# A change to a kernel

A Trainium2 kernel in Tile. Each change is traced through the code before it is run; then its result is given, and at the end why.

## The inputs

From the reference program:

~~~python
D_MODEL = 1024
BATCH = 1
SEQ = 256
DEPTH = 2
GRID_W = 64
CTX_LEN = 256
N_MIXERS = 2
N_A = (DEPTH + 1) // 2
N_B = DEPTH // 2
N_MOD = 9
D_FF = 2816
CONV_DIM = D_MODEL
CONV_W = 3
MLA_HEADS = 8
QK_NOPE = 128
QK_ROPE = 64
QK_HEAD = QK_NOPE + QK_ROPE
V_HEAD = 128
Q_LORA = 256
KV_LORA = 128
ROPE_BASE = 10000.0
QK_SCALE = QK_HEAD ** -0.5
Q_BLOCK = 128
EPS = 1e-6
kernel_name = "hybrid_shortconv_mla_macaron_dit"
_drawn_inputs = setup_inputs
def setup_inputs(seed: int = 0) -> dict:
    key = jax.random.key(seed)
    ks = jax.random.split(key, 24)
    f32 = jnp.float32
    def nrm(k, shape, scale):
        return jax.random.normal(k, shape, f32) * scale
    def gain(k, shape):
        return 1.0 + 0.1 * jax.random.normal(k, shape, f32)
    D = D_MODEL
    return {
        "x": nrm(ks[0], (BATCH, SEQ, D), 1.0),
        "c": nrm(ks[1], (BATCH, D), 1.0),
        "ctx": nrm(ks[2], (BATCH, CTX_LEN, D), 1.0),
        "c_ctx": nrm(ks[3], (D,), 1.0),
        "w_mod": nrm(ks[4], (DEPTH, D, N_MOD * D), 0.5 * D ** -0.5),
        "b_mod": nrm(ks[5], (DEPTH, N_MOD * D), 0.02),
        "g_norm": gain(ks[6], (DEPTH, 3, D)),
        "ffn_w1": nrm(ks[7], (DEPTH, 2, D, D_FF), D ** -0.5),
        "ffn_w3": nrm(ks[8], (DEPTH, 2, D, D_FF), D ** -0.5),
        "ffn_w2": nrm(ks[9], (DEPTH, 2, D_FF, D), D_FF ** -0.5),
        "sc_w_in": nrm(ks[10], (N_A, D, 3 * CONV_DIM), D ** -0.5),
        "sc_conv": nrm(ks[11], (N_A, CONV_W, CONV_DIM), CONV_W ** -0.5),
        "sc_w_out": nrm(ks[12], (N_A, CONV_DIM, D), CONV_DIM ** -0.5),
        "mla_w_a": nrm(ks[13], (N_B, D, Q_LORA + KV_LORA + QK_ROPE), D ** -0.5),
        "mla_g_qa": gain(ks[14], (N_B, Q_LORA)),
        "mla_w_uq": nrm(ks[15], (N_B, Q_LORA, MLA_HEADS * QK_HEAD), Q_LORA ** -0.5),
        "mla_g_kva": gain(ks[16], (N_B, KV_LORA)),
        "mla_w_ukv": nrm(ks[17], (N_B, KV_LORA, MLA_HEADS * (QK_NOPE + V_HEAD)), KV_LORA ** -0.5),
        "mla_g_q": gain(ks[18], (N_B, QK_HEAD)),
        "mla_g_k": gain(ks[19], (N_B, QK_HEAD)),
        "mla_w_o": nrm(ks[20], (N_B, MLA_HEADS * V_HEAD, D), (MLA_HEADS * V_HEAD) ** -0.5),
    }
def setup_inputs(seed=0):
    import zlib
    import numpy as np
    out = dict(_drawn_inputs(seed))
    spreads = {}
    factors = {'ctx': 3.897, 'mla_g_qa': 8.0, 'mla_g_kva': 8.0, 'mla_g_q': 8.0, 'mla_g_k': 8.0}
    for name, (base, spread) in spreads.items():
        noise = np.random.default_rng([zlib.crc32(name.encode()), seed]).standard_normal(out[name].shape)
        drawn = base * np.exp(spread * noise) if base else spread * noise
        out[name] = __import__('jax').numpy.asarray(drawn.astype(out[name].dtype))
    for name, factor in factors.items():
        out[name] = (out[name] * factor).astype(out[name].dtype)
    return out
~~~

## The kernel

This version passes the check below. Parts that the changes do not touch are left out, as marked.

~~~python
from contextlib import ExitStack, contextmanager
import numpy as np
import concourse.bass as bass
import concourse.tile as tile
from concourse import mybir
from concourse._compat import with_exitstack
F32 = mybir.dt.float32
F32R = mybir.dt.float32r
AF = mybir.ActivationFunctionType
ALU = mybir.AluOpType
AX = mybir.AxisListType
P = 128
D = 1024
ND = D // P
NLAT = 256
NCTX = 256
T = NLAT + NCTX
DEPTH = 2
NMOD = 9
DFF = 2816
NF = DFF // P
PARTS = ((0, 7), (7, 14), (14, 22))
GMAX = 8
HEADS = 8
QK_NOPE = 128
QK_ROPE = 64
QK_HEAD = QK_NOPE + QK_ROPE
V_HEAD = 128
Q_LORA = 256
KV_LORA = 128
QK_SCALE = QK_HEAD ** -0.5
KR_N = KV_LORA + QK_ROPE
FIRST_ORDER = """
g0 R0 h00 l00 r0 x0 f0 Y0 h01 l01 R1 Y1 U0 A00
n1 h10 h11 h20 h21 l10 l11 g1 r1 x1 U1 A10 l20 l21 f1 a1 y1 U2 A20 A01
n2 g2 r2 A11 x2 f2 a2 n3 y2 A21 A02 a3 y3
g3 r3 A12 x3 f3 n4 a4 y4 h02 h03 l02 l03 A22 A03 A13 A23 n5 a5 y5 h12 h13 l12 l13 h22 h23 l22 l23 A04
g4 r4 A14 n6 x4 f4 a6 n7 y6 A24 A05 a7 y7 A15 A25 q Z A06 A07 A16 A17 A26 A27
"""
FIRST_MOD = ((0, 1), (1, 1), (2, 2), (4, 2), (6, 2))
MLA_ORDER = """L0 Q01 Q00 Q02 L1 R N0 n0 n1 T1 Q12 T0 Q10 n2 n3 Q11 N1 X1 n4 n5 D0 n6 n7 D1 D2 D3 D4 D5 D6 O0 D7 U K00 L2 L3 K10 T2 T3 V0 X3 K20 K30 O1 V1 V2 V3 H K31 K21 K11 K01"""
FILL = (5, 14, 1, 6, 0)
EPS = 1e-6
GRID_W = 64
ROPE_BASE = 10000.0
LAT = (0, NLAT)
CTX = (NLAT, T)
ALL = (0, T)
V_BMOD = 0
V_GN = V_BMOD + DEPTH * NMOD * ND
V_CONV = V_GN + DEPTH * 3 * ND
V_GQA = V_CONV + 3 * ND
V_GKVA = V_GQA + 2
V_GQN = V_GKVA + 1
V_GKN = V_GQN + 1
V_GQR = V_GKN + 1
V_GKR = V_GQR + 64
V_N = V_GKR + 64
NB = 3
RAWB = 2
MODB = 4
EARLY = ("gh", "gl", None, "gh")
NROW = 16
CP = 32
MOD_US = 8.0
WCOLS = 16 * P
NZ = NLAT + 2
ZCUT = 3
class Kern:
    def __init__(self, ctx, tc, a, out):
        self.ctx, self.tc, self.nc, self.a, self.out = ctx, tc, tc.nc, a, out
        pool = lambda name, bufs=1, **k: ctx.enter_context(tc.tile_pool(name=name, bufs=bufs, **k))
        self.const = pool("const")
        self.big = pool("big")
        self.wp = pool("wp", NB)
        self.rawp = pool("rawp", RAWB)
        self.tmp = pool("tmp", 2)
        self.psum = pool("psum", 8, space=bass.MemoryType.PSUM)
        self.n = 0
    def nm(self, s):
        self.n += 1
        return f"{s}_{self.n}"
    @contextmanager
    def in_order(self):
# ... lines 85 to 90 left out
        for i in traced[at:]:
            if i.engine in prev:
                self.tc.add_manual_dep(
# ... lines 94 to 97 left out
    def mmps(self):
        return self.psum.tile([P, T], F32, tag="mm", name=self.nm("mm"))
    def plan(self):
        a = self.a
        u = []
        def ffn(l, s):
            for i, (f0, f1) in enumerate(PARTS):
                for f in range(f0, f1):
                    u.append((a["w13"][l, s, f], 16 * P))
                for d in range(ND // 2):
                    u.append((a[f"w2_{i}"][l, s, d], 2 * (f1 - f0) * P))
        ffn(0, 0)
        for ch in range(ND):
# ... lines 111 to 130 left out
    def dma_to(self, j):
        while self.dma_pos < min(j, len(self.units)):
            ap, n = self.units[self.dma_pos]
            t = self.rawp.tile([P, WCOLS], F32, tag="raw", name=self.nm("raw"))
            self.nc.sync.dma_start(t[:, :n], ap)
            self.raw[self.dma_pos] = t
            self.dma_pos += 1
    def wslot(self):
        return [self.wp.tile([P, WCOLS], F32R, tag=t, name=self.nm(t)) for t in ("wh", "wl")]
    def conv_unit(self, j, fine=False):
        if j >= len(self.units):
            return
        n = self.units[j][1]
        self.dma_to(j + 1)
        raw = self.raw.pop(j)
        h, l = self.wslot()
        step = n // (4 if fine else 2) // P * P
        for b0 in range(0, n, step):
            b1 = min(b0 + step, n)
            self.nc.scalar.copy(h[:, b0:b1], raw[:, b0:b1])
            self.nc.vector.tensor_tensor(
                l[:, b0:b1], raw[:, b0:b1], h[:, b0:b1].bitcast(F32), ALU.subtract
            )
        self.ready[j] = (h, l)
        if not self.hold:
            self.dma_to(j + 1 + RAWB)
    def take(self):
        i = self.pos
        self.pos += 1
        return (i,) + self.ready.pop(i)
    def done(self, u, fine=False):
        self.conv_unit(u[0] + NB, fine)
    def mm3(self, ps, c, u, b, x, k, start, stop):
        _, wh, wl = u
        xh, xl = x
        o = ps[:, c[0]:c[1]]
        b = slice(b * P, (b + 1) * P)
        mm = self.nc.tensor.matmul
        mm(o, wh[:, b], xh[:, k, c[0]:c[1]], start=start, stop=False)
        mm(o, wl[:, b], xh[:, k, c[0]:c[1]], start=False, stop=False)
        mm(o, wh[:, b], xl[:, k, c[0]:c[1]], start=False, stop=stop)
    def group(self, ps, c, u, b0, x, ks):
        for n, k in enumerate(ks):
            self.mm3(ps, c, u, b0 + k, x, k, n == 0, n == len(ks) - 1)
    def split(self, src, h, l, scale=None):
        if scale is None:
            self.nc.scalar.copy(h, src)
            self.nc.vector.tensor_tensor(l, src, h.bitcast(F32), ALU.subtract)
        else:
            self.nc.scalar.activation(h, src, AF.Copy, scale=scale)
            self.nc.vector.scalar_tensor_tensor(l, src, scale, h.bitcast(F32), ALU.mult, ALU.subtract)
    def mod_setup(self):
        nc = self.nc
        self.mod = self.const.tile([P, DEPTH, NMOD * ND, 2], F32, name="mod")
        self.fin = self.const.tile([P, DEPTH, NMOD * ND, 2], F32, name="fin")
        self.mod_order = []
        for l in range(DEPTH):
            for js in ((0, 1), (2,), (3, 4), (5,), (6, 7), (8,)):
                for c in range(ND):
                    for j in js:
                        self.mod_order.append((l, j, c))
        self.mod_pos = NROW
        self.mod_dma = 0
        self.mod_tiles = {}
        self.credit = 0.0
    def mod_dma_to(self, j):
        while self.mod_dma < min(j, len(self.mod_order)):
            i = self.mod_dma
            if i < 16 and EARLY[i // 4]:
                if i % 4 == 0:
                    self.early = self.big.tile([P, 4, D], F32, tag=EARLY[i // 4], name=self.nm("early"))
                t = self.early[:, i % 4, :]
            else:
                t = self.gp.tile([P, D], F32, tag="wm", name=self.nm("wm"), bufs=MODB)
            self.nc.sync.dma_start(t, self.a["wmod"][i])
            self.mod_tiles[i] = t
            self.mod_dma += 1
    def mod_step(self):
        if self.mod_pos >= len(self.mod_order):
            return
        nc = self.nc
        i = self.mod_pos
        self.mod_pos += 1
        l, j, c = self.mod_order[i]
        m = j * ND + c
        b = self.vec[:, V_BMOD + l * NMOD * ND + m:V_BMOD + l * NMOD * ND + m + 1]
        self.mod_dma_to(i + 1)
        w = self.mod_tiles.pop(i)
        for cond in range(2):
            o = self.mod[:, l, m, cond:cond + 1]
            junk = self.gp.tile([P, D], F32, tag="junk", name=self.nm("junk"), bufs=1)
            ins = nc.vector.tensor_tensor_reduce(
                junk, w, self.crow[:, cond, :], 1.0, 0.0, ALU.mult, ALU.add, o
            )
            self.tc.keep_in_program_order(ins)
        if not self.hold:
            self.mod_dma_to(i + 1 + MODB)
        src, dst = self.mod[:, l, m, :], self.fin[:, l, m, :]
        if j in (1, 4, 7):
            g = V_GN + (l * 3 + j // 3) * ND + c
            nc.vector.tensor_scalar(dst, src, b, 1.0, ALU.add, ALU.add)
            nc.vector.tensor_scalar(dst, dst, self.vec[:, g:g + 1], None, ALU.mult)
        elif j in (2, 8):
            nc.vector.tensor_scalar(dst, src, b, 0.5, ALU.add, ALU.mult)
        else:
            nc.vector.tensor_scalar(dst, src, b, None, ALU.add)
    def mod_rows(self, g):
        nc = self.nc
        c, n = FIRST_MOD[g]
        ws = [self.mod_tiles.pop(i) for i in range(2 * c, 2 * (c + n))]
        pr = self.mmps()
        for k in range(ND):
            for q, w in enumerate(ws):
                nc.tensor.matmul(
                    pr[q * CP:(q + 1) * CP, 0:P], self.cTp[:, k, :], w[:, k * P:(k + 1) * P],
                    start=k == 0, stop=k == ND - 1, tile_position=(0, q * CP))
        self.mrow = pr
    def mod_copy(self, g):
        row = self.gp.tile([P, P], F32, tag="row", name=self.nm("row"), bufs=1)
        m = 2 * CP * FIRST_MOD[g][1]
        self.nc.scalar.copy(row[0:m, :], self.mrow[0:m, 0:P])
        self.mrow = row
    def mod_turn(self, g):
        pc = self.mmps()
        m = 2 * CP * FIRST_MOD[g][1]
        self.nc.tensor.transpose(pc[:, 0:m], self.mrow[0:m, :], self.ident[0:m, 0:m])
        self.mrow = pc
    def mod_fin(self, g):
        nc = self.nc
        c, n = FIRST_MOD[g]
        src = self.mrow[:, 0:2 * CP * n].rearrange("p (c j x) -> p c j x", c=n, j=2)
        for j in (1, 0):
            m = j * ND + c
            v = lambda o: self.vec[:, o:o + n].unsqueeze(2).broadcast_to([P, n, 2])
            dst = self.fin[:, 0, m:m + n, :]
            nc.vector.tensor_tensor(dst, src[:, :, j, 0:2], v(V_BMOD + m), ALU.add)
            if j:
                nc.vector.scalar_tensor_tensor(dst, dst, 1.0, v(V_GN + c), ALU.add, ALU.mult)
    def mod_need(self, l, js):
        need = max(i for i, (a, j, c) in enumerate(self.mod_order) if a == l and j in js)
        while self.mod_pos <= need:
            self.mod_step()
    def f(self, l, j, c, cond):
        return self.fin[:, l, j * ND + c, cond:cond + 1]
    def bg(self, us, quiet=False):
        self.credit += us
        n = 0
        while self.credit >= MOD_US and not quiet and n < 3:
            self.credit -= MOD_US
            self.mod_step()
            n += 1
    def rsqrt(self, ss, n, w, out):
        nc = self.nc
        y = self.tmp.tile([P, T], F32, tag="t0", name=self.nm("ry"))
        m = self.tmp.tile([P, T], F32, tag="t1", name=self.nm("rm"))
        nc.scalar.activation(y[:, :w], ss, AF.Ln, bias=self.eps, scale=1.0 / n)
        nc.scalar.activation(y[:, :w], y[:, :w], AF.Exp, scale=-0.5)
        nc.vector.tensor_scalar(m[:, :w], ss, -0.5 / n, -0.5 * EPS, ALU.mult, ALU.add)
        q = self.tmp.tile([P, T], F32, tag="t2", name=self.nm("rq"), bufs=1)
        nc.vector.tensor_tensor(q[:, :w], y[:, :w], y[:, :w], ALU.mult)
        nc.vector.tensor_tensor(q[:, :w], q[:, :w], m[:, :w], ALU.mult)
        nc.vector.scalar_tensor_tensor(out, q[:, :w], 1.5, y[:, :w], ALU.add, ALU.mult)
    def square_acc(self, d, c):
        nc = self.nc
        sq = self.tmp.tile([P, T], F32, tag="sq", name=self.nm("sq"))
        nc.scalar.activation(sq[:, c[0]:c[1]], self.h[:, d, c[0]:c[1]], AF.Square)
        if d == ND - 1:
            return sq
        if d == 0:
            nc.gpsimd.tensor_copy(self.acc[:, c[0]:c[1]], sq[:, c[0]:c[1]])
        else:
            nc.gpsimd.tensor_tensor(
                self.acc[:, c[0]:c[1]], self.acc[:, c[0]:c[1]], sq[:, c[0]:c[1]], ALU.add
            )
        return sq
    def norm_stats(self, c, sq):
        nc = self.nc
        ss = self.mmps()
        o = ss[:, c[0]:c[1]]
        nc.tensor.matmul(o, self.ones, self.acc[:, c[0]:c[1]], start=True, stop=False)
        nc.tensor.matmul(o, self.ones, sq[:, c[0]:c[1]], start=False, stop=True)
        return ss
    def norm_apply(self, ss, c, l, j0, cond):
        w = c[1] - c[0]
        r = self.tmp.tile([P, T], F32, tag="rstd", name=self.nm("rstd"))
        self.rsqrt(ss[:, c[0]:c[1]], D, w, r[:, :w])
        for k in range(ND):
            self.norm_chunk(r[:, :w], c, l, j0, cond, k)
        return r[:, :w]
    def norm_chunk(self, r, c, l, j0, cond, k, t=None):
        nc = self.nc
        w = c[1] - c[0]
        if t is None:
            t = self.tmp.tile([P, T], F32, tag="t0", name=self.nm("nt"))[:, :w]
            nc.vector.tensor_tensor(t, self.h[:, k, c[0]:c[1]], r, ALU.mult)
        u = self.tmp.tile([P, T], F32, tag="t1", name=self.nm("nu"))[:, :w]
        sh, a = self.f(l, j0, k, cond), self.f(l, j0 + 1, k, cond)
        yh, yl = self.yh[:, k, c[0]:c[1]], self.yl[:, k, c[0]:c[1]]
        nc.scalar.activation(yh, t, AF.Identity, bias=sh, scale=a)
        nc.vector.tensor_scalar(u, t, a, sh, ALU.mult, ALU.add)
        nc.vector.tensor_tensor(yl, u, yh.bitcast(F32), ALU.subtract)
    def new_y(self):
        self.yh = self.big.tile([P, ND, T], F32R, tag="yh", name=self.nm("yh"))
        self.yl = self.big.tile([P, ND, T], F32R, tag="yl", name=self.nm("yl"))
        self.y = (self.yh, self.yl)
    def new_g(self):
        gh = self.big.tile([P, GMAX, T], F32R, tag="gh", name=self.nm("gh"))
        gl = self.big.tile([P, GMAX, T], F32R, tag="gl", name=self.nm("gl"))
        return gh, gl
    def residual(self, ps, d, c, l, j):
        for cond, r in ((0, LAT), (1, CTX)):
            lo, hi = max(c[0], r[0]), min(c[1], r[1])
            if lo < hi:
                hh = self.h[:, d, lo:hi]
                self.nc.vector.scalar_tensor_tensor(
                    hh, ps[:, lo:hi], self.f(l, j, d, cond), hh, ALU.mult, ALU.add
                )
    def out_pair(self, u, x, ks, l, j, nxt, ctx_on):
        nk = len(ks)
        ds = (ND - 2, ND - 1)
        for e, d in enumerate(ds):
            ps = self.mmps()
            self.group(ps, LAT, u, e * nk, x, ks)
            self.residual(ps, d, LAT, l, j)
            sq = self.square_acc(d, LAT)
        self.new_y()
        cps = [self.mmps(), self.mmps()] if ctx_on else []
        steps = [(e, n) for e in range(len(cps)) for n in range(nk)]
        cut = 3 * nk // 4
        for e, n in steps[:cut]:
            self.mm3(cps[e], CTX, u, e * nk + ks[n], x, ks[n], n == 0, n == nk - 1)
        ss = self.norm_stats(LAT, sq)
        for e, n in steps[cut:]:
            self.mm3(cps[e], CTX, u, e * nk + ks[n], x, ks[n], n == 0, n == nk - 1)
        self.tc.keep_in_program_order(
            self.nc.scalar.preload_act_table_set("natural_log_exp_and_others"))
        self.norm_apply(ss, LAT, nxt[0], nxt[1], 0)
        self.pending = None
        if ctx_on:
            for e, d in enumerate(ds):
                self.residual(cps[e], d, CTX, l, j)
                sq2 = self.square_acc(d, CTX)
            self.pending = lambda: self.norm_apply(self.norm_stats(CTX, sq2), CTX, nxt[0], nxt[1], 1)
    def in_first(self, lat, ctx):
        for k in range(ND):
            for f in lat:
                f(k)
            if k == 1 and self.pending is not None:
                self.pending()
                self.pending = None
        for k in range(ND):
            for f in ctx:
                f(k)
    def by_k(self, c, ps, u, b0):
        return lambda k: self.mm3(ps, c, u, b0 + k, self.y, k, k == 0, k == ND - 1)
    def ffn_epi(self, p1, p3, g, f, w):
        nc = self.nc
        gh, gl = g
        s = self.tmp.tile([P, T], F32, tag="t3", name=self.nm("s"))
        nc.scalar.activation(s[:, :w], p1[:, :w], AF.Silu)
        nc.vector.tensor_tensor(s[:, :w], p3[:, :w], s[:, :w], ALU.mult)
        self.split(s[:, :w], gh[:, f, :w], gl[:, f, :w])
    def first_early(self, un, pss, g, l, j0):
        nc = self.nc
        def mms(ks):
            for k in ks:
                for u, pp in zip(un, pss):
                    for p, b in zip(pp, (0, ND)):
                        self.mm3(p, (0, NZ), u, b + k, self.z, k, k == 0, k == ND - 1)
        mms(range(ZCUT))
        ss = self.norm_stats(LAT, self.z_sq)
        self.tc.keep_in_program_order(
            nc.scalar.preload_act_table_set("natural_log_exp_and_others"))
        mms(range(ZCUT, ND))
        self.new_y()
        r = self.norm_apply(ss, LAT, l, j0, 0)
        for f, (p1, p3) in enumerate(pss):
            b = self.tmp.tile([P, 2], F32, tag="zb", name=self.nm("zb"))
            s = self.tmp.tile([P, T], F32, tag="t3", name=self.nm("zs"))[:, :NLAT]
            t = self.tmp.tile([P, T], F32, tag="sq", name=self.nm("zt"))[:, :NLAT]
# ... lines 411 to 417 left out
    def ffn(self, l, s, ctx_on, nxt, start=None, late=False):
        c = ALL if ctx_on else LAT
        w = c[1]
        us = w * 3 * ND / 2.37e3
        jg = 2 if s == 0 else 8
        for part, (f0, f1) in enumerate(PARTS):
            g = self.new_g()
            nf = f1 - f0
            first = 0
            if part == 0:
                first = 3 if start is not None else 2
                un, pss = [], []
                def more(n):
                    for _ in range(n):
                        un.append(self.take())
                        pss.append((self.mmps(), self.mmps()))
# ... lines 434 to 440 left out
                elif start is not None:
                    start(un, pss, more)
                else:
                    self.in_first(mk(LAT), mk(CTX) if ctx_on else [])
                for f, (u, (p1, p3)) in enumerate(zip(un, pss)):
                    if nxt is not None:
# ... lines 447 to 460 left out
            for i in range(ND // 2):
                u = self.take()
                if end and i == 0 and nxt is not None:
                    self.mod_need(*nxt[2])
                if end and late and i >= ND // 2 - 2:
                    for e in range(2):
                        ps = self.mmps()
                        self.group(ps, LAT, u, e * nf, g, ks)
                        self.residual(ps, 2 * i + e, LAT, l, jg)
                        sq = self.square_acc(2 * i + e, LAT)
                    held.append(u)
                    self.late = held, g, ks, jg, sq
                    continue
                if end and i == ND // 2 - 1 and nxt is not None:
                    self.out_pair(u, g, ks, l, jg, nxt, ctx_on)
                    self.done(u, True)
                    continue
                for e in range(2):
# ... lines 479 to 482 left out
                    if end:
                        if nxt is not None:
                            self.square_acc(d, c)
                        else:
                            self.nc.sync.dma_start(self.out[d], self.h[:, d, :NLAT])
                near = end and nxt is not None and i > 0
                self.done(u, near)
                self.bg(2 * us * nf / ND, near)
    def conv_epi(self, pc, pu, pb, z, ch):
        nc = self.nc
        cs = self.tmp.tile([P, T], F32, tag="t3", name=self.nm("cs"))
        cu = self.tmp.tile([P, T], F32, tag="t0", name=self.nm("cu"))
        o = self.tmp.tile([P, T], F32, tag="t1", name=self.nm("co"))
        nc.scalar.copy(cs, pc)
        nc.vector.tensor_tensor(cu, pu, cs, ALU.mult)
        w = lambda i: self.vec[:, V_CONV + i * ND + ch:V_CONV + i * ND + ch + 1]
# ... lines 499 to 510 left out
    def conv(self, l, nxt):
        z = self.new_g()
        for ch in range(ND):
            if ch != 1:
                ucu, ps = self.take(), [self.mmps() for _ in range(2)]
            else:
                ucu, ps = nxt_cu
            ub = self.take()
            ps.append(self.mmps())
            wb = ((ucu, 0), (ucu, ND), (ub, 0))
            if ch == 0:
                self.in_first([self.by_k(LAT, p, *w) for p, w in zip(ps, wb)], [])
                nxt_cu = self.take(), [self.mmps() for _ in range(2)]
                for p, b in zip(nxt_cu[1], (0, ND)):
                    self.group(p, LAT, nxt_cu[0], b, self.y, range(ND))
                self.in_first([], [self.by_k(CTX, p, *w) for p, w in zip(ps, wb)])
            else:
                for p, (u, b) in zip(ps, wb):
                    c = CTX if ch == 1 and u is ucu else ALL
                    self.group(p, c, u, b, self.y, range(ND))
            self.conv_epi(*ps, z, ch)
# ... lines 532 to 536 left out
        for i in range(ND // 2):
# ... lines 538 to 540 left out
            if i == ND // 2 - 1:
                self.out_pair(u, z, list(range(ND)), l, 5, nxt, True)
            else:
                for e in range(2):
                    d = 2 * i + e
                    ps = self.mmps()
                    self.group(ps, ALL, u, e * ND, z, range(ND))
                    self.residual(ps, d, ALL, l, 5)
                    self.square_acc(d, ALL)
                self.bg(10.4, i > 0)
            self.done(u, i > 0)
    def rot(self, src, tt, tabs, out, nh):
        nc = self.nc
        n = nh * QK_ROPE
        z = self.tmp.tile([P, T], F32, tag="t3", name=self.nm("rz"))[:, :n]
        hv = lambda x: x.rearrange("p (h r) -> p h r", h=nh)
        tb = lambda t: t[:, tt:tt + 1, :].broadcast_to([P, nh, QK_ROPE])
        nc.vector.tensor_tensor(hv(out), hv(src), tb(tabs[0]), ALU.mult)
        nc.vector.tensor_tensor(hv(z), hv(src), tb(tabs[1]), ALU.mult)
        v4 = lambda x: x.rearrange("p (g e f) -> p g e f", e=2, f=QK_ROPE // 4)
        for e in range(2):
            o = v4(out)[:, :, e, :]
            nc.gpsimd.tensor_tensor(o, o, v4(z)[:, :, 1 - e, :], ALU.add)
    def tiny_rsqrt(self, ss, n, cols, mp):
        nc = self.nc
        ts = [mp.tile([P, 16], F32, tag=f"r{i}", name=self.nm("r"), bufs=4)[:, :cols] for i in range(4)]
        y, m, q, o = ts
        nc.scalar.activation(y, ss, AF.Ln, bias=self.eps, scale=1.0 / n)
        nc.scalar.activation(y, y, AF.Exp, scale=-0.5)
        nc.vector.tensor_scalar(m, ss, -0.5 / n, -0.5 * EPS, ALU.mult, ALU.add)
        nc.vector.tensor_tensor(q, y, y, ALU.mult)
        nc.vector.tensor_tensor(q, q, m, ALU.mult)
        nc.vector.scalar_tensor_tensor(o, q, 1.5, y, ALU.add, ALU.mult)
        return o
    def sumsq(self, src, nh, w, out, scale=1.0):
        nc = self.nc
        for i in range(nh):
            j = self.tmp.tile([P, T], F32, tag="t2", name=self.nm("sj"), bufs=1)
            nc.scalar.activation(
                j[:, :w], src[:, i * w:(i + 1) * w], AF.Square, scale=scale, accum_out=out[:, i:i + 1]
            )
    def headsq(self, src, nh, out):
        nc = self.nc
        j = self.tmp.tile([P, T], F32, tag="sq", name=self.nm("hq"))
        nc.scalar.activation(j, src, AF.Square)
        nc.vector.tensor_reduce(out, j.rearrange("p (h r) -> p h r", h=nh), AX.X, ALU.add)
    def heads_acc(self, src, nh, out):
        j = self.tmp.tile([P, T], F32, tag="sq", name=self.nm("hq"))
        w = T // nh
        for i in range(nh):
            s = slice(i * w, (i + 1) * w)
            self.nc.scalar.activation(j[:, s], src[:, s], AF.Square, accum_out=out[:, i:i + 1])
    def mla(self, l, nxt, mp):
        nc = self.nc
        v = lambda i: self.vec[:, i:i + 1]
        mm = nc.tensor.matmul
        small = lambda n, tag: mp.tile([P, n], F32, tag=tag, name=self.nm(tag), bufs=4)
        arh = self.big.tile([P, GMAX * T], F32R, tag="gh", name="arh")
        arl = self.big.tile([P, GMAX * T], F32R, tag="gl", name="arl")
# ... lines 600 to 605 left out
        ot = [mp.tile([P, HEADS, NLAT], F32R, tag=f"ot{i}", name=f"ot{i}") for i in range(2)]
        kn = mp.tile([P, 4, HEADS * P], F32, tag="kn", name="kn")
        krr = self.cst[:, P:].rearrange("p (t r) -> p t r", t=4)
        sskr = mp.tile([P, 4], F32, tag="sskr", name="sskr")
        gqk = mp.tile([P, 1], F32, tag="gqk", name="gqk")
# ... lines 611 to 616 left out
        def out_step(d, n):
            if n == 0:
                cps[d] = self.mmps()
            self.mm3(cps[d], CTX, held[(d - d0) // 2], (d % 2) * nk + ks[n], g, ks[n], n == 0, n == nk - 1)
        def out_end(d):
            self.residual(cps[d], d, CTX, l, jg)
            return self.square_acc(d, CTX)
        self.new_y()
        steps = [(d, n) for d in range(d0, ND) for n in range(nk)]
        def fill(n):
            for _ in range(min(n, len(steps))):
                d, i = steps.pop(0)
                out_step(d, i)
                if i == nk - 1:
                    sqs[d] = out_end(d)
                    if d % 2:
                        self.done(held[(d - d0) // 2], d == d0 + 1)
# ... lines 634 to 636 left out
        fill(FILL[0])
        ss = self.norm_stats(LAT, sq)
        fill(FILL[1])
        self.norm_apply(ss, LAT, l, 3, 0)
        ua = self.take()
        pc = [self.mmps() for _ in range(2)]
        def down(u, tt, c0, w, k):
            _, wh, wl = u
            ws = slice(k * w, (k + 1) * w)
            ts = slice(tt * P, (tt + 1) * P)
            o = (pa[tt] if c0 else pc[tt])[:, c0:c0 + w]
            mm(o, self.yh[:, k, ts], wh[:, ws], start=k == 0, stop=False)
            mm(o, self.yh[:, k, ts], wl[:, ws], start=False, stop=False)
            mm(o, self.yl[:, k, ts], wh[:, ws], start=False, stop=k == ND - 1)
# ... lines 651 to 660 left out
        def chain(tt, c0, w, n):
            p = (pa[tt] if c0 else pc[tt])[:, c0:c0 + w]
            st = small(1, "sa")
            self.sumsq(p, 1, w, st, w ** -0.5)
            r = self.tiny_rsqrt(st, 1, 1, mp)
            t = self.tmp.tile([P, T], F32, tag="t0", name=self.nm("ta"))
            nc.vector.tensor_scalar(t[:, 0:w], p, r, None, ALU.mult)
            ct[tt, n] = t
        def chain_t(tt, w, n):
            for i in range(w // P):
                c = i * NLAT + tt * P
                nc.tensor.transpose(
                    (pq if n else pk[-1])[:, c:c + P], ct[tt, n][:, i * P:(i + 1) * P], self.ident)
        def chain_kr(tt):
            kr = pa[tt][:, Q_LORA + KV_LORA:Q_LORA + KR_N]
            self.sumsq(kr, 1, QK_ROPE, sskr[:, tt:tt + 1])
            if tt < 2:
                self.rot(kr, tt, tabs["k"], krr[:, tt, :], 1)
            else:
                nc.vector.tensor_tensor(krr[:, tt, :], kr, gk, ALU.mult)
        def ck_split(tt):
            s = slice((tt - 1) * P, (tt + 1) * P)
            self.split(pk[-1][:, s], ckT[0][:, s], ckT[1][:, s], v(V_GKVA))
# ... lines 684 to 697 left out
        uq = [self.take(), self.take()]
        ss = self.norm_stats(CTX, sqs[ND - 1])
        nc.gpsimd.tensor_scalar(gq, gq, QK_SCALE, None, ALU.mult)
        tabs = {}
# ... lines 702 to 710 left out
        def q_mm(tt, piece):
# ... lines 712 to 722 left out
            if piece == 2:
                self.headsq(ps, HEADS, st[:, 0:8])
            else:
                self.headsq(ps, 4, st[:, 8 + 4 * piece:12 + 4 * piece])
        def q_norm(tt):
# ... lines 728 to 731 left out
            for piece in range(2):
                t = self.tmp.tile([P, T], F32, tag="t1", name=self.nm("tn"))
# ... lines 734 to 739 left out
            t = self.tmp.tile([P, T], F32, tag="t0", name=self.nm("tr"))
# ... lines 741 to 745 left out
        def q_out(tt, src):
            ts = slice(tt * P, (tt + 1) * P)
            for t, dst, h0, g in src:
                tp = self.mmps()
                for i in range(4):
                    nc.tensor.transpose(tp[:, i * P:(i + 1) * P], t[:, i * P:(i + 1) * P], self.ident)
                self.split(
                    tp.rearrange("p (h t) -> p h t", h=4),
                    dst[0][:, h0:h0 + 4, ts], dst[1][:, h0:h0 + 4, ts], g)
        rctx = self.tmp.tile([P, T], F32, tag="rstd", name=self.nm("rstd"))[:, :NCTX]
        def ctx_chunk(k):
            t = self.tmp.tile([P, T], F32, tag="t0", name=self.nm("nt"))[:, :NCTX]
            nc.gpsimd.tensor_tensor(t, self.h[:, k, NLAT:], rctx, ALU.mult)
            u = self.tmp.tile([P, T], F32, tag="t3", name=self.nm("nu"))[:, :NCTX]
            nc.scalar.activation(u, t, AF.Identity, bias=self.f(l, 3, k, 1), scale=self.f(l, 4, k, 1))
            self.split(u, self.yh[:, k, NLAT:], self.yl[:, k, NLAT:])
        def ctx_down(k):
            if k == 0:
                pa.extend(self.mmps() for _ in range(2))
                pk.append(self.mmps())
            for tt in (2, 3):
                down(uk, tt, Q_LORA, KR_N, k)
        def kv_chain(tt):
            chain(tt, Q_LORA, KV_LORA, 0)
            chain_kr(tt)
        def kv_mm(tt, piece):
            ts = slice(tt * P, (tt + 1) * P)
            p = self.mmps()
            _, wh, wl = kv[0]
            s = slice(piece * T, (piece + 1) * T)
            mm(p, ckT[0][:, ts], wh[:, s], start=True, stop=False)
            mm(p, ckT[0][:, ts], wl[:, s], start=False, stop=False)
            mm(p, ckT[1][:, ts], wh[:, s], start=False, stop=True)
            return p
        def v_tile(tt):
            for i in range(2):
                p = kv_mm(tt, 2 + i)
                s = slice(i * T, (i + 1) * T)
                self.split(p, vv[0][:, tt, s], vv[1][:, tt, s])
# ... lines 785 to 798 left out
        kv, src = [], {}
        def step(op, *n):
# ... lines 801 to 814 left out
            elif op == "U":
                self.done(uk)
                kv.append(self.take())
                ts = [self.big.tile([P, ND, T], F32R, tag=tg, name="v" + tg) for tg in ("yh", "yl")]
# ... lines 819 to 834 left out
        def keys(j):
            kts[j] = kt = self.wslot()
            for i in range(3):
                tp = self.mmps()
                for tt in range(4):
                    if i < 2:
                        src = kn[:, tt, (2 * j + i) * P:(2 * j + i + 1) * P]
                    else:
                        src = self.h[:, 2 * tt + j // 2, NLAT + (j % 2) * P:NLAT + (j % 2 + 1) * P]
                    nc.tensor.transpose(tp[:, tt * P:(tt + 1) * P], src, self.ident)
                s = slice(i * T, (i + 1) * T)
                self.split(tp, kt[0][:, s], kt[1][:, s])
        def scores(i):
# ... lines 848 to 854 left out
            S = self.mmps()
# ... lines 856 to 863 left out
            ps[i] = p = self.tmp.tile([P, T], F32, tag=("t0", "t1")[qb], name=self.nm("p"))
# ... lines 865 to 869 left out
        def probs(i):
            hd, qb = i // 2, i % 2
            j, e = hd // 2, hd % 2
            if i % 4 == 0:
                pts[j] = self.wslot()
            p = ps.pop(i)
            tp = self.mmps()
            for t in range(4):
                nc.tensor.transpose(tp[:, t * P:(t + 1) * P], p[:, t * P:(t + 1) * P], self.ident)
            qs = slice(qb * P, (qb + 1) * P)
            pv = [x[:, e * 4 * NLAT:(e + 1) * 4 * NLAT].rearrange("p (k t) -> p k t", k=4) for x in pts[j]]
            self.split(tp.rearrange("p (k t) -> p k t", k=4), pv[0][:, :, qs], pv[1][:, :, qs])
        def values(hd):
            j, e = hd // 2, hd % 2
            pv = [x[:, e * 4 * NLAT:(e + 1) * 4 * NLAT].rearrange("p (k t) -> p k t", k=4) for x in pts[j]]
            o = self.mmps()[:, :NLAT]
            vs = slice(hd * P, (hd + 1) * P)
            for t in range(4):
                mm(o, vv[0][:, t, vs], pv[0][:, t, :], start=t == 0, stop=False)
                mm(o, vv[0][:, t, vs], pv[1][:, t, :], start=False, stop=False)
                mm(o, vv[1][:, t, vs], pv[0][:, t, :], start=False, stop=t == 3)
            self.split(o, ot[0][:, hd, :], ot[1][:, hd, :])
        for op in MLA_ORDER.split():
            step(op[0], *(int(x) for x in op[1:]))
        n = 2 * HEADS
        for i in range(n):
            if i % 4 == 1 and i + 4 < n:
                keys(i // 4 + 1)
            if i + 2 < n:
                scores(i + 2)
            if i % 2 == 0 and i:
                values(i // 2 - 1)
            if i == n - 1:
                u = self.take()
                po = [self.mmps() for _ in range(2)]
                for e, p in enumerate(po):
                    for k in range(4):
                        self.mm3(p, LAT, u, e * ND + k, ot, k, k == 0, False)
            probs(i)
            if i == n - 5:
# ... lines 910 to 914 left out
        z = mp.tile([P, 2, ND, NZ], F32R, tag="kn", name="z")
# ... lines 916 to 918 left out
        for i in range(ND // 2):
            if i:
                u = self.take()
            for e in range(2):
                d = 2 * i + e
                if i:
                    p = self.mmps()
                    self.group(p, LAT, u, e * ND, ot, range(ND))
                else:
                    p = po[e]
                    for k in range(4, ND):
                        self.mm3(p, LAT, u, e * ND + k, ot, k, False, k == ND - 1)
                self.residual(p, d, LAT, l, 5)
                self.split(self.h[:, d, :NLAT], zh[:, d, :NLAT], zl[:, d, :NLAT], self.f(l, ja, d, 0))
                self.z_sq = self.square_acc(d, LAT)
            self.done(u, i > 1)
    def build(self):
        nc, a = self.nc, self.a
        self.plan()
        self.cT = self.const.tile([P, ND, 2], F32, name="cT")
        self.vec = self.const.tile([P, V_N], F32, name="vec")
        self.cst = self.const.tile([P, P + 4 * QK_ROPE], F32, name="cst")
        self.ones = self.const.tile([P, P], F32, name="ones")
        self.eps = self.const.tile([P, 1], F32, name="eps")
        self.acc = self.const.tile([P, T], F32, name="acc")
        self.h = self.big.tile([P, ND, T], F32, tag="h", name="h")
        self.ident = self.cst[:, 0:P]
        self.cos = self.cst[:, P:P + 2 * QK_ROPE].rearrange("p (t r) -> p t r", t=2)
        self.sin = self.cst[:, P + 2 * QK_ROPE:].rearrange("p (t r) -> p t r", t=2)
        nc.gpsimd.memset(self.ones, 1.0)
        nc.gpsimd.memset(self.eps, EPS)
        with self.tc.tile_pool(name="gp", bufs=1) as gp:
# ... lines 951 to 958 left out
            def load(i):
                if i % 2 == 0:
                    self.stage = self.rawp.tile([P, WCOLS], F32, tag="raw", name=self.nm("raw"))
                t = self.stage[:, i % 2 * 8 * P:(i % 2 + 1) * 8 * P].rearrange("p (e n) -> p e n", e=2)
                src = self.units[i % 3][0].rearrange("p (e n) -> p e n", e=2)
                raws[i] = t
                b = slice(i // 3 * 4 * P, (i // 3 + 1) * 4 * P)
                nc.sync.dma_start(t, src[:, :, b])
# ... lines 967 to 978 left out
            self.crow = gp.tile([P, 2, D], F32, name="crow")
            cf = self.crow.rearrange("p a b -> p (a b)")
            nc.sync.dma_start(cf, a["cc"].broadcast_to([P, 2 * D]))
            self.cTp = gp.tile([P, ND, CP], F32, name="cTp")
# ... lines 983 to 985 left out
            for d in range(ND):
                sq = self.tmp.tile([P, T], F32, tag=("sq", "t3", "t0", "t1")[d % 4], name=self.nm("sq"))
                nc.scalar.activation(sq, self.h[:, d, :], AF.Square)
                if d == 0:
                    sq0 = sq
                else:
                    nc.vector.tensor_tensor(self.acc, sq0 if d == 1 else self.acc, sq, ALU.add)
            r = self.tmp.tile([P, T], F32, tag="rstd", name=self.nm("rstd"))
            ry, rm = [self.tmp.tile([P, T], F32, tag=t, name=self.nm("r")) for t in ("t0", "t1")]
            rq = self.tmp.tile([P, T], F32, tag="t2", name=self.nm("rq"), bufs=1)
            nc.scalar.preload_act_table_set("natural_log_exp_and_others")
            halves = [slice(*c) for c in (LAT, CTX)]
            ss = []
            for c in halves:
                ss.append(self.mmps()[:, c])
                nc.tensor.matmul(ss[-1], self.ones, self.acc[:, c], start=True, stop=True)
            for o, c in zip(ss, halves):
                nc.scalar.activation(ry[:, c], o, AF.Ln, bias=self.eps, scale=1.0 / D)
                nc.scalar.activation(ry[:, c], ry[:, c], AF.Exp, scale=-0.5)
            nts = {}
            nts[0] = self.tmp.tile([P, T], F32, tag="t0", name=self.nm("nt"))
            def rstd(i):
                c, o = halves[i], ss[i]
                nc.vector.tensor_scalar(rm[:, c], o, -0.5 / D, -0.5 * EPS, ALU.mult, ALU.add)
                nc.vector.tensor_tensor(rq[:, c], ry[:, c], ry[:, c], ALU.mult)
                nc.vector.tensor_tensor(rq[:, c], rq[:, c], rm[:, c], ALU.mult)
                nc.vector.scalar_tensor_tensor(r[:, c], rq[:, c], 1.5, ry[:, c], ALU.add, ALU.mult)
                nc.vector.tensor_tensor(nts[0][:, c], self.h[:, 0, c], r[:, c], ALU.mult)
            nus = {}
            def nt(k):
                nts[k] = self.tmp.tile([P, T], F32, tag="t0", name=self.nm("nt"))
                nc.vector.tensor_tensor(nts[k], self.h[:, k, :], r, ALU.mult)
            def nu(k):
                u = nus[k] = self.tmp.tile([P, T], F32, tag="t1", name=self.nm("nu"))
                for cond, c in enumerate(halves):
                    nc.scalar.activation(
                        u[:, c], nts[k][:, c], AF.Identity,
                        bias=self.f(0, 0, k, cond), scale=self.f(0, 1, k, cond))
                nc.scalar.copy(self.yh[:, k, :], u)
            def yl(k):
                nc.vector.tensor_tensor(self.yl[:, k, :], nus[k], self.yh[:, k, :].bitcast(F32), ALU.subtract)
            order = FIRST_ORDER.split()
            slots = {}
            def piece(op, j, p):
                if j not in slots:
                    slots[j] = self.ready[j] = tuple(self.wslot())
                h, l = slots[j]
                raw = raws[p // 2 * 3 + j][:, p % 2, :]
                b = p % 2 * ND * P + p // 2 * 4 * P
                b = slice(b, b + 4 * P)
                if op == "h":
                    nc.scalar.copy(h[:, b], raw)
                else:
                    nc.vector.tensor_tensor(l[:, b], raw, h[:, b].bitcast(F32), ALU.subtract)
            def run(ops, un=None, pss=None, more=None):
                for op in ops:
                    k = int(op[1:2] or 0)
                    k2 = int(op[2:3] or 0)
                    o = op[0]
                    if o == "g":
                        self.mod_rows(k)
                    elif o == "r":
                        self.mod_copy(k)
                    elif o == "x":
                        self.mod_turn(k)
                    elif o == "f":
                        self.mod_fin(k)
                    elif o == "R":
                        rstd(k)
                    elif o == "q":
                        nc.scalar.preload_act_table_set("silu_and_others")
                        for i in range(2):
                            nc.scalar.activation(self.crow[:, i], self.crow[:, i], AF.Silu)
                    elif o == "m":
                        self.mod_step()
                    elif o in "hl":
                        piece(o, k, k2)
                    elif o == "n":
                        nt(k)
                    elif o == "a":
                        nu(k)
                    elif o == "y":
                        yl(k)
                    elif o == "Y":
                        c = (LAT, CTX)[k]
                        self.norm_chunk(r[:, halves[k]], c, 0, 0, k, 0, nts[0][:, halves[k]])
                    elif o == "U":
                        more(1)
                    elif o == "A":
                        for c in (LAT, CTX) if k2 == 0 and k == 0 else (ALL,):
                            for p, b in zip(pss[k], (0, ND)):
                                self.mm3(p, c, un[k], b + k2, self.y, k2, k2 == 0 and c != CTX, k2 == ND - 1)
                    elif o == "Z":
                        self.hold = False
            cut = next(i for i, o in enumerate(order) if o[0] == "U")
            run(order[:cut])
            def start(un, pss, more):
                run(order[cut:], un, pss, more)
                first.__exit__(None, None, None)
            self.pending = None
            self.ffn(0, 0, True, (0, 3, (0, (3, 4))), start)
            self.conv(0, (0, 6, (0, (6, 7))))
            self.ffn(0, 1, True, (1, 0, (1, (0, 1))))
            self.ffn(1, 0, True, (1, 3, (1, (3, 4))), late=True)
            self.mod_need(1, (8,))
        with self.tc.tile_pool(name="mp", bufs=1) as mp:
            self.mla(1, (1, 6, (1, (6, 7))), mp)
            self.ffn(1, 1, False, None)
@with_exitstack
def tile_backbone(ctx: ExitStack, tc: tile.TileContext, a: dict, out: bass.AP):
    Kern(ctx, tc, a, out).build()
def _by_rows(l, j, c):
    return l == 0 and j < 2
def _tables():
    nf = QK_ROPE // 4
    t = np.arange(NLAT)
    pos = np.stack([t // GRID_W, t % GRID_W]).astype(np.float32)
    inv = (np.float32(ROPE_BASE) ** (-np.arange(nf, dtype=np.float32) / np.float32(nf))).astype(np.float32)
    cos = np.zeros((NLAT, QK_ROPE), np.float32)
    sin = np.zeros((NLAT, QK_ROPE), np.float32)
    for r in range(QK_ROPE):
        ax, hf, f = r // 32, (r // 16) % 2, r % 16
        ang = (pos[ax] * inv[f]).astype(np.float32)
        cos[:, r] = np.cos(ang)
        sin[:, r] = -np.sin(ang) if hf else np.sin(ang)
    lay = lambda m: m.reshape(2, P, QK_ROPE).transpose(1, 0, 2).reshape(P, 2 * QK_ROPE)
    return np.concatenate([np.eye(P, dtype=np.float32), lay(cos), lay(sin)], axis=1)
def _cols(v):
    return v.reshape(-1, P).T
def layout(x, c, ctx, c_ctx, w_mod, b_mod, g_norm, ffn_w1, ffn_w3, ffn_w2,
           sc_w_in, sc_conv, sc_w_out, mla_w_a, mla_g_qa, mla_w_uq, mla_g_kva,
           mla_w_ukv, mla_g_q, mla_g_k, mla_w_o):
    C = np.ascontiguousarray
    o = {}
    o["hT"] = C(np.concatenate([x[0], ctx[0]], 0).T.reshape(ND, P, T).transpose(1, 0, 2))
    o["cc"] = C(np.concatenate([c[0], c_ctx])[None])
    o["cT"] = C(np.stack([c[0], c_ctx], 1).reshape(ND, P, 2).transpose(1, 0, 2))
    wn = w_mod.reshape(DEPTH, ND, P, NMOD, ND, P).transpose(0, 3, 4, 2, 1, 5)
    wm = w_mod.transpose(0, 2, 1).reshape(DEPTH, NMOD, ND, P, D)
    parts = []
    for l in range(DEPTH):
        for js in ((0, 1), (2,), (3, 4), (5,), (6, 7), (8,)):
            for ch in range(ND):
                for j in js:
                    nat = _by_rows(l, j, ch)
                    parts.append(wn[l, j, ch].reshape(P, D) if nat else wm[l, j, ch])
    o["wmod"] = np.stack(parts)
    w13 = np.stack([ffn_w1, ffn_w3], 2).reshape(DEPTH, 2, 2, ND, P, NF, P)
    o["w13"] = C(w13.transpose(0, 1, 5, 4, 2, 3, 6).reshape(DEPTH, 2, NF, P, 2 * ND * P))
    for i, (f0, f1) in enumerate(PARTS):
        w2 = ffn_w2[:, :, f0 * P:f1 * P].reshape(DEPTH, 2, f1 - f0, P, ND // 2, 2, P)
        o[f"w2_{i}"] = C(w2.transpose(0, 1, 4, 3, 5, 2, 6).reshape(DEPTH, 2, ND // 2, P, -1))
    ci = sc_w_in[0].reshape(ND, P, 3, ND, P)
# ... lines 1139 to 1160 left out
def kernel(**inputs):
# ... lines 1162 to 1165 left out
    args = {
        k: nc.dram_tensor(k, v.shape, mybir.dt.from_np(v.dtype), kind="ExternalInput").ap()
        for k, v in arrays.items()
    }
    out = nc.dram_tensor("out", (ND, P, NLAT), F32, kind="ExternalOutput").ap()
# ... lines 1171 to 1176 left out
~~~

## The check

Each version is built for the chip and then run in the instruction-level simulator with its race detector on. The run must end, and the outputs must be finite and agree with the reference within bounds. A version can fail by a data race, a semaphore race, a deadlock, NaN or inf, wrong values, a read of memory that it has not written, or a refusal by the build. The simulator fills memory that was never written with NaN and refuses most reads of bytes that still belong to an earlier tile. Tile gives a tile its slot at its first write; tiles of one tag take their slots in the order in which the code first writes them, while other ready work may be reordered; a deadlock over slots is found when the kernel is built.

## Change 1, to the kernel above

~~~diff
--- before.py
+++ after.py
@@ -31,9 +31,8 @@
 QK_SCALE = QK_HEAD ** -0.5
 KR_N = KV_LORA + QK_ROPE
 FIRST_ORDER = """
-g0 R0 h00 l00 r0 x0 f0 Y0 h01 l01 R1 Y1 U0 A00
-n1 h10 h11 h20 h21 l10 l11 g1 r1 x1 U1 A10 l20 l21 f1 a1 y1 U2 A20 A01
-n2 g2 r2 A11 x2 f2 a2 n3 y2 A21 A02 a3 y3
+g0 R0 h00 R1 r0 x0 g1 f0 l00 Y0 h01 l01 U0 A00 r1 x1 Y1 A0x f1 n1 a1 y1 h10 h11 l10 l11 U1 A10 h20 h21 l20 l21 U2 A20
+n2 g2 r2 A01 x2 f2 a2 A11 n3 y2 a3 A21 y3 A02
 g3 r3 A12 x3 f3 n4 a4 y4 h02 h03 l02 l03 A22 A03 A13 A23 n5 a5 y5 h12 h13 l12 l13 h22 h23 l22 l23 A04
 g4 r4 A14 n6 x4 f4 a6 n7 y6 A24 A05 a7 y7 A15 A25 q Z A06 A07 A16 A17 A26 A27
 """
@@ -183,6 +182,7 @@
         nc = self.nc
         self.mod = self.const.tile([P, DEPTH, NMOD * ND, 2], F32, name="mod")
         self.fin = self.const.tile([P, DEPTH, NMOD * ND, 2], F32, name="fin")
+        self.mrow = {}
         self.mod_order = []
         for l in range(DEPTH):
             for js in ((0, 1), (2,), (3, 4), (5,), (6, 7), (8,)):
@@ -244,21 +244,21 @@
                 nc.tensor.matmul(
                     pr[q * CP:(q + 1) * CP, 0:P], self.cTp[:, k, :], w[:, k * P:(k + 1) * P],
                     start=k == 0, stop=k == ND - 1, tile_position=(0, q * CP))
-        self.mrow = pr
+        self.mrow[g] = pr
     def mod_copy(self, g):
         row = self.gp.tile([P, P], F32, tag="row", name=self.nm("row"), bufs=1)
         m = 2 * CP * FIRST_MOD[g][1]
-        self.nc.scalar.copy(row[0:m, :], self.mrow[0:m, 0:P])
-        self.mrow = row
+        self.nc.scalar.copy(row[0:m, :], self.mrow[g][0:m, 0:P])
+        self.mrow[g] = row
     def mod_turn(self, g):
         pc = self.mmps()
         m = 2 * CP * FIRST_MOD[g][1]
-        self.nc.tensor.transpose(pc[:, 0:m], self.mrow[0:m, :], self.ident[0:m, 0:m])
-        self.mrow = pc
+        self.nc.tensor.transpose(pc[:, 0:m], self.mrow[g][0:m, :], self.ident[0:m, 0:m])
+        self.mrow[g] = pc
     def mod_fin(self, g):
         nc = self.nc
         c, n = FIRST_MOD[g]
-        src = self.mrow[:, 0:2 * CP * n].rearrange("p (c j x) -> p c j x", c=n, j=2)
+        src = self.mrow.pop(g)[:, 0:2 * CP * n].rearrange("p (c j x) -> p c j x", c=n, j=2)
         for j in (1, 0):
             m = j * ND + c
             v = lambda o: self.vec[:, o:o + n].unsqueeze(2).broadcast_to([P, n, 2])
@@ -1040,7 +1040,7 @@
             def run(ops, un=None, pss=None, more=None):
                 for op in ops:
                     k = int(op[1:2] or 0)
-                    k2 = int(op[2:3] or 0)
+                    k2 = int(op[2:3].strip("x") or 0)
                     o = op[0]
                     if o == "g":
                         self.mod_rows(k)
@@ -1072,7 +1072,7 @@
                     elif o == "U":
                         more(1)
                     elif o == "A":
-                        for c in (LAT, CTX) if k2 == 0 and k == 0 else (ALL,):
+                        for c in ((CTX,) if op == "A0x" else (LAT,) if k2 == 0 and k == 0 else (ALL,)):
                             for p, b in zip(pss[k], (0, ND)):
                                 self.mm3(p, c, un[k], b + k2, self.y, k2, k2 == 0 and c != CTX, k2 == ND - 1)
                     elif o == "Z":
~~~

### Trace

1. The diff, hunk by hunk.
 - `FIRST_ORDER`: R1 moves ahead of r0, and g1 ahead of f0. A00 loses its CTX half to the new token A0x. r1 x1 f1 n1 a1 y1 come before h10..l11, and A01, A11, A21, A02 are respread. Touches psum tag mm, tmp t0/t1, gp row, wp wh/wl, raw stages.
 - `mod_setup`: `self.mrow = {}`.
 - `mod_rows`, `mod_copy`, `mod_turn`, `mod_fin`: `mrow` keyed by g, popped in `mod_fin`.
 - `k2` parse: `.strip("x")`.
 - The "A" branch: CTX alone for A0x, LAT alone for A00, ALL otherwise.

2. The parse. For "A0x", `op[1:2]` is "0" and `op[2:3].strip("x")` is "", so k=0, k2=0. For "x1", `op[2:3]` is empty and k=1, with o="x". "A00" gives (LAT,), "A10" and "A20" give (ALL,), "A01" gives (ALL,). Every token parses.

3. Are all 24 products still issued once? Unit 0: A00 + A0x, A01, A02, A03..A07. Unit 1: A10, A11, A12, A13..A17. Unit 2: A20, A21, A22..A27. Lines 1 and 2 hold A00, A0x, A10, A20, A01, A11, A21, A02. The unchanged lines start at A12 and hold the rest. U0 U1 U2, h/l 0..2 with pieces 0 and 1, n1..n3, a1..a3, y1..y3, g0..g2, r, x, f 0..2 are each present once. None is lost or doubled.

4. Accumulation in the unit 0 banks. A00 runs `mm(o, wh.., xh.., start=start)` with start True on columns 0..255 of each of two banks. The Trainium skill's PSUM page says such a matmul clears the bits of the whole 2 KiB bank in the quadrants written. A0x then uses start = `k2 == 0 and c != CTX` = False on columns 256..511, where the bits are clear, so its first product overwrites and the next two add. Could anything in between set or clear those bits? Between A00 and A0x the PE has only x1, which writes `pc`, another live tile of tag mm with its own bank. A01 on ALL comes after A0x and adds to both halves. The order with A01 ahead of A0x does not occur. This closes.

5. Data for A00 and A0x. A00 reads yh/yl[:,0,LAT], written by Y0, which comes before it. A0x reads yh/yl[:,0,CTX], written by Y1 (`c = (LAT, CTX)[k]`, cond 1, chunk 0), and "Y1 A0x" keeps the writer first. Y0 and Y1 read fin chunk 0 from f0 and nts[0] halves from R0 and R1, all ahead. Weights: block 0 and block ND lie in pieces 0 and 1 (columns 0..511 and 1024..1535), written by h00, h01, l00, l01 before U0.

6. Later chunks. A10 follows h10 h11 l10 l11; A20 follows h20 h21 l20 l21. A01/A11/A21 read chunk 1, written by a1 and y1 after f1 and n1; n1 needs r in full, so R0 and R1. A02 follows a2 and y2; f2 covers chunks 2 and 3 (n=2), and a2, a3 come after f2. y3 precedes A03. Blocks 1 to 3 lie in pieces 0 and 1 too. No read runs ahead of its writer.

7. `mrow`. g0 stores pr at key 0, r0 replaces it by row, x0 by pc, g1 stores key 1, f0 pops key 0. With one attribute g1 before f0 would hand f0 the wrong tile; the key prevents that. r1, x1, f1 use key 1. Groups 2, 3, 4 each run g, r, x, f. Is the dict there before g0? `mod_order`, which `mod_dma_to` needs, is set in the same `mod_setup`, so that call must come before the tiles g0 pops are loaded.

8. PSUM slots, 8 of tag mm. First writes: ss0, ss1, pr0, pc0, pr1, unit 0's two, pc1 = 8. The ninth and tenth (A10) need two free: ss0 and ss1 have their last reads in R0 and R1, pr0 in r0, pc0 in f0, pr1 in r1, pc1 in f1, all before A10 in code. After A20 six are held, leaving two for pr2 and pc2; pr2 is free after r2, and pc2 after f2, before pc3. pr3 takes a slot after r2 freed pr2. No tile waits on a later instruction.

9. tmp slots, 2 each. t0: ry, nts0, nt1, nt2, nt3. nt1 takes ry's slot, last read in R1, earlier. nt2 takes nts0's slot, last read in Y1, earlier than n2. nt3 takes nt1's, last read by a1; nt4 takes nt2's, last read by a2. t1: rm, Y0's u, Y1's u, nu1, nu2, nu3. Y1's u takes rm's slot, read last in R1. nu1 takes Y0's u; nu2 takes Y1's u; nu3 (a3) takes nu1's, last read y1; a4 takes nu2's, last read y2, earlier. Tag row has 1 slot: r1 follows x0, r2 follows x1. These close.

10. Engine order, assuming `in_order` (partly left out) keeps each engine's program order. ACT: h00, r0, Y0's yh, h01, r1, Y1's yh, a1, h10, h11, ... DVE: R0, R1, f0, l00, Y0's u and yl, l01, Y1's, f1, n1, y1, l10, ... PE: g0, x0, g1, A00, x1, A0x, A10, ... r1 waits for g1; x1 waits for r1; f1 waits for x1; a1 waits for n1 and f1; y1 waits for a1; A01 waits for y1. Each wait points backwards in code, so no compute cycle forms.

11. The DMA side. raw has 2 slots and `load(i)` fills three stages; stage 2 (raws 4, 5) waits for the last reads of raws 0 and 1, now l11. l11 now stands behind f1, hence behind g1 and `mod_tiles` 2 and 3. Could SP hold those tiles' loads behind `load(4)`? That would be a cycle that the old order, with l11 ahead of g1, did not have. The calls are in left-out lines and this is not settled by printed code. No token of the order loads mod tiles, and tiles 0..3 share the first "gh" early tile, so g0's pair is adjacent to g1's in `mod_dma_to`. A load of 2 and 3 after 4 units of raw data is possible but unnatural.

12. Is `mod_tiles` 2, 3 present when g1 is traced, now before `cut` and so before `self.ffn`? g0 pops 0 and 1 there, and `run` never calls `mod_dma_to`; the setup lines for 2..3 are left out. The second "gh" early tile (12..15) waits for g0 and g1, and g1 is now earlier, which only relaxes it.

13. Weighing. Values, PSUM bits, slots and writer order all close on printed lines. The riskiest new access is A0x's write with start False after the split; "Y1 A0x" and the zero region cleared by A00 close it. What is left is the unseen SP order around `load(4)` and mod tiles 2 and 3, which would show as a deadlock found at the build. The forecast is a pass.

Verdict before the run: it passes the check (chance of passing: 86 in 100).

### Result

The version passed the check. It also gave the right result on a Trainium2 chip.

## Why change 1 passed

A near version read memory that it had not written, or went out of bounds:

~~~text
RuntimeError: Attempt to read data for psum tensor mm_33_208 (id: 5) accessed memory that's partially uninitialized
~~~

From that version to this one:

~~~diff
--- before.py
+++ after.py
@@ -183,4 +183,5 @@
         self.mod = self.const.tile([P, DEPTH, NMOD * ND, 2], F32, name="mod")
         self.fin = self.const.tile([P, DEPTH, NMOD * ND, 2], F32, name="fin")
+        self.mrow = {}
         self.mod_order = []
         for l in range(DEPTH):
@@ -244,19 +245,19 @@
                     pr[q * CP:(q + 1) * CP, 0:P], self.cTp[:, k, :], w[:, k * P:(k + 1) * P],
                     start=k == 0, stop=k == ND - 1, tile_position=(0, q * CP))
-        self.mrow = pr
+        self.mrow[g] = pr
     def mod_copy(self, g):
         row = self.gp.tile([P, P], F32, tag="row", name=self.nm("row"), bufs=1)
         m = 2 * CP * FIRST_MOD[g][1]
-        self.nc.scalar.copy(row[0:m, :], self.mrow[0:m, 0:P])
-        self.mrow = row
+        self.nc.scalar.copy(row[0:m, :], self.mrow[g][0:m, 0:P])
+        self.mrow[g] = row
     def mod_turn(self, g):
         pc = self.mmps()
         m = 2 * CP * FIRST_MOD[g][1]
-        self.nc.tensor.transpose(pc[:, 0:m], self.mrow[0:m, :], self.ident[0:m, 0:m])
-        self.mrow = pc
+        self.nc.tensor.transpose(pc[:, 0:m], self.mrow[g][0:m, :], self.ident[0:m, 0:m])
+        self.mrow[g] = pc
     def mod_fin(self, g):
         nc = self.nc
         c, n = FIRST_MOD[g]
-        src = self.mrow[:, 0:2 * CP * n].rearrange("p (c j x) -> p c j x", c=n, j=2)
+        src = self.mrow.pop(g)[:, 0:2 * CP * n].rearrange("p (c j x) -> p c j x", c=n, j=2)
         for j in (1, 0):
             m = j * ND + c
~~~

The change moves g1 between x0 and f0: `r0 x0 g1 f0`. It therefore holds two row groups open at once. The easiest break is `mod_fin` for group 0 picking up group 1's tile. `self.mrow[g] = pr` and `self.mrow.pop(g)` keep the two apart: x0 leaves its transposed bank under key 0, g1 stores under key 1, and f0 pops key 0.

The near version lacks just this keying. There `self.mrow = pr` in g1 replaces x0's `pc`, and f0 then takes `self.mrow[:, 0:2 * CP * n]`, 128 partitions by 64 columns, as its source and reads two columns for each j on all 128 partitions. For `FIRST_MOD[1] = (1, 1)`, g1 makes two column tiles of 32 partitions, so it writes only partitions 0 to 63. Partitions 64 to 127 were never written in that tile, which fits "partially uninitialized" for a psum tensor of tag mm. The message does not name the reader, so f0's first read is likely. The rule comes from the message and the stated check: no read of unwritten PSUM.

The split A00/A0x also holds. By the Trainium skill's PSUM page, the LAT matmul with start clears the bits of the whole bank, so the CTX product with start False overwrites first and then adds.

The trace in hindsight. Step 7 decided it: it names the single attribute as what would hand f0 the wrong tile, though step 13 ranks A0x as the riskiest access instead. Step 12 is false in "`run` never calls `mod_dma_to`": the "m" branch calls `self.mod_step()`, which calls `self.mod_dma_to(i + 1)`; the order merely holds no m token. Step 11 is false in "4 units of raw data": each `load` moves 8 * P of a unit's 16 * P columns, so four loads are two units. Steps 10, 11 and 12 rested on left-out lines. The pass settles that `mrow` exists before g0, that mod tiles 2 and 3 are present at g1, and that no cycle through `load(4)` forms.

To carry over. When a reordering lets a second group start before the first has been consumed, check every attribute that carries a tile between the steps: each group needs its own key, and the reader must get the tile that its own group wrote.
